# A change to a kernel

A Trainium2 kernel in Tile. Each change is traced through the code before it is run; then its result is given, and at the end why.

## The inputs

From the reference program:

~~~python
D_MODEL = 1024
BATCH = 1
SEQ = 512
DEPTH = 2
HEAD_DIM = 64
ROPE_DIMS = HEAD_DIM // 4
ROPE_THETA = 500000.0
Q_BLOCK = 128
CONV_W = 3
CONV_WIDTH = 512
DIFF_HEADS = 4
DIFF_V_DIM = 2 * HEAD_DIM
NSA_HEADS = 8
NSA_GROUPS = 2
NSA_HPG = NSA_HEADS // NSA_GROUPS
CMP_BLOCK = 32
CMP_STRIDE = 16
SEL_BLOCK = 64
SEL_TOPK = 16
N_LOCAL_SEL = 2
WINDOW = 512
PHI_HIDDEN = 128
BRANCH_WIDTH = 512
N_BRANCHES = 3
D_FF = 2816
ALPHA = (2 * DEPTH) ** 0.25
BETA = (8 * DEPTH) ** -0.25
LN_EPS = 1e-5
NEG = -1e30
BIG = 1e30
COL_SIZES = (CONV_WIDTH, CONV_WIDTH, CONV_WIDTH,
             DIFF_HEADS * 2 * HEAD_DIM, DIFF_HEADS * 2 * HEAD_DIM, DIFF_HEADS * DIFF_V_DIM,
             NSA_HEADS * HEAD_DIM, 6 * NSA_GROUPS * HEAD_DIM, N_BRANCHES * NSA_HEADS,
             N_BRANCHES * D_MODEL)
D_IN = sum(COL_SIZES)
SPLIT_POINTS = tuple(int(c) for c in np.cumsum(COL_SIZES)[:-1])
N_MIXERS = 2
N_A_LAYERS = (DEPTH + 1) // 2
N_B_LAYERS = DEPTH // 2
RMS_EPS = 1e-6
def setup_inputs(seed=0):
    out = dict(first_inputs(seed))
    for name, value in second_inputs(seed + 1).items():
        if name != "x":
            out[name + "_2"] = value
    return out
def setup_inputs(seed=0):
    import zlib
    import numpy as np
    out = dict(_drawn_inputs(seed))
    spreads = {}
    factors = {'diff_lambda': 2.957,
     'diff_subln': 6.569,
     'ffn_conv_b': 3.234,
     'a_gate_b_2': 8.0,
     'b_w1_2': 8.0,
     'b_w2_2': 8.0,
     'b_a0_2': 3.055,
     'b_a1_2': 3.023,
     'b_a2_2': 3.154,
     'b_gn_b_2': 8.0,
     'nsa_cmp_pos': 4.416,
     'a_conv_b_2': 3.256,
     'a_b_out_2': 3.48}
    for name, (base, spread) in spreads.items():
        noise = np.random.default_rng([zlib.crc32(name.encode()), seed]).standard_normal(out[name].shape)
        drawn = base * np.exp(spread * noise) if base else spread * noise
        out[name] = __import__('jax').numpy.asarray(drawn.astype(out[name].dtype))
    for name, factor in factors.items():
        out[name] = (out[name] * factor).astype(out[name].dtype)
    return out
~~~

## The kernel

This version passes the check below. Parts that the changes do not touch are left out, as marked.

~~~python
import math
from contextlib import ExitStack, contextmanager
import numpy as np
import concourse.bass as bass
import concourse.tile as tile
from concourse import mybir
F32 = mybir.dt.float32
F32R = mybir.dt.float32r
I32 = mybir.dt.int32
AF = mybir.ActivationFunctionType
OP = mybir.AluOpType
AX = mybir.AxisListType
S = 512
D = 1024
NT = 4
KC = 8
FF = 2816
NF = 22
LN_EPS = 1e-5
ALPHA = 4.0 ** 0.25
NEG = -1e30
class Rows:
    def __init__(self, tiles, n):
        self.tiles, self.n = tiles, n
    def __getitem__(self, i):
        p, t, s = i
        return self.tiles[t // self.n].rearrange("p (a w) -> p a w", a=self.n)[p, t % self.n, s]
NOSYNC = mybir.DependencyInfo(mybir.DependencyClass.NoSync, mybir.DependencyReason.DATA)
LEADS = dict(ffn=(0, 22, 1), cross=(0, 1, 2), mlp=(0, 1, 2), lru=(8, 9))
KAP = 0.5 * math.exp(-0.5)
NCH = 8
RMS_EPS = 1e-6
ROW_G, ROW_BOUT, ROW_MEM, ROW_GN = 10, 22, 23, 24
MAGIC = 1597463007.0
LAM_INIT = [0.8 - 0.6 * math.exp(-0.3 * l) for l in range(2)]
NSA_C, DIFF_C, GATE_C = 3072, 1536, 4376
def t_units(w):
    k, m = w.shape
    return np.ascontiguousarray(
        w.reshape(k // 128, 128, m // 128, 128).transpose(2, 1, 0, 3)).reshape(m // 128, 128, k)
def n_units(w, cb=512):
    k, m = w.shape
    return np.ascontiguousarray(
        w.reshape(k // 256, 2, 128, m // cb, cb).transpose(3, 0, 2, 1, 4)).reshape(-1, 128, 2 * cb)
def col(v):
    return np.ascontiguousarray(np.asarray(v).reshape(-1, 128).T)
HP = np.concatenate([np.arange(h * 64, h * 64 + 64) for h in (0, 4, 1, 5, 2, 6, 3, 7)])
class Cols:
    def __init__(self):
        self.parts, self.off, self.n = [], {}, 0
    def add(self, name, a):
        self.off[name] = (self.n, a.shape[1])
        self.parts.append(a)
        self.n += a.shape[1]
    def array(self):
        return np.ascontiguousarray(np.concatenate(self.parts, axis=1))
# ... lines 57 to 77 left out
def rwkv_consts():
    c = Cols()
    c.add("scan", np.tile((np.arange(256) % 64 != 0).astype(np.float32)[None, :], (128, 1)))
# ... lines 81 to 108 left out
def layout(p):
# ... lines 110 to 115 left out
    for l in range(2):
        rows.append(np.concatenate([p["diff_lambda"][l].reshape(-1), np.tile(p["diff_subln"][l], 4),
# ... lines 118 to 164 left out
class Core:
    def __init__(self, ctx, tc, I, out, coff, voff):
        self.tc, self.nc, self.I, self.out = tc, tc.nc, I, out
        nc = tc.nc
        P = lambda n: ctx.enter_context(tc.tile_pool(name=n, bufs=1))
# ... lines 170 to 172 left out
        self.ps = ctx.enter_context(tc.tile_pool(name="ps", bufs=1, space=bass.MemoryType.PSUM))
        self.dr = ctx.enter_context(tc.tile_pool(name="dr", bufs=1, space=bass.MemoryType.DRAM))
# ... lines 175 to 177 left out
        self.cst = self.gb.tile([128, nco], F32, name="cst")
        self.vec = self.sb.tile([128, nve], F32, name="vec")
        nc.sync.dma_start(self.cst, I["cst"])
        nc.gpsimd.dma_start(self.vec, I["vec"])
        self.ident = self.c("ident")
        self.ident_r = self.sb.tile([128, 128], F32R, name="ident_r")
        self.mask_r = self.sb.tile([128, 128], F32R, name="mask_r")
# ... lines 185 to 187 left out
    def c(self, n):
        o, w = self.coff[n]
        return self.cst[:, o:o + w]
    def v(self, n, j=None):
        o, w = self.voff[n]
        return self.vec[:, o:o + w] if j is None else self.vec[:, o + j:o + j + 1]
    def t(self, shape, tag, bufs, dt=F32, name=None):
        return self.sb.tile(shape, dt, tag=tag, bufs=self.cfg.get(tag, bufs), name=name or tag)
    def g(self, shape, tag, bufs, dt=F32, name=None):
        return self.gb.tile(shape, dt, tag=tag, bufs=bufs, name=name or tag)
    @contextmanager
    def phase(self, which="sb", **cfg):
        old = getattr(self, which), self.cfg
        self.nph += 1
        with self.tc.tile_pool(name=f"{which}{self.nph}", bufs=1, reuse_waits="tile") as p:
            setattr(self, which, p)
            if which == "sb":
                self.cfg = cfg
            yield
            setattr(self, which, old[0])
            self.cfg = old[1]
    def late(self, ins):
        return self.tc.keep_in_program_order(ins)
    def banks(self, n):
        return [self.bank("mm") for _ in range(min(n, 3))] + [self.bank("av") for _ in range(n - 3)]
    def bank(self, tag):
        return self.ps.tile([128, 512], F32, tag=tag, bufs={"mm": 3, "av": 1, "sc": 2, "tr": 2}[tag], name=tag)
    def row(self, i, w=1024, o=0, tag=None):
        if tag:
            t = self.t([128, w], tag, 1, name="row")
        elif self.nb is not None:
            t = self.nb.tile([128, w], F32, tag="row", bufs=3, name="row")
        else:
            t = self.t([128, w], "pp", 3, name="row")
        self.row_dma(t, i, w, o)
        return t
    def row_dma(self, t, i, w, o):
        src = self.I["rows"]
        self.late(self.nc.sync.dma_start(t, bass.AP(tensor=src.tensor, offset=src.offset + i * 1024 + o,
                                                    ap=[[0, 128], [1, w]])))
    def W(self, name, u):
        nc = self.nc
        w = self.I[name].shape[2]
        st = self.wp.tile([128, w], F32, tag="wst", bufs=2, name="wst")
        nc.sync.dma_start(st, self.I[name][u])
        hi = self.wp.tile([128, w], F32R, tag="whi", bufs=4, name="whi")
        lo = self.wp.tile([128, w], F32R, tag="wlo", bufs=3, name="wlo")
        nc.scalar.activation(hi, st, AF.Copy)
        nc.gpsimd.tensor_sub(lo, st, hi.bitcast(F32))
        return hi, lo
    def mm3(self, out, lh, ll, rh, rl, start, stop):
        mm = self.nc.tensor.matmul
        mm(out, lh, rh, start=start, stop=False)
        mm(out, lh, rl, start=False, stop=False)
        return mm(out, ll, rh, start=False, stop=stop)
    def split(self, hi, lo, src, scale=1.0):
        nc = self.nc
        nc.scalar.activation(hi, src, AF.Copy, scale=scale)
        if scale == 1.0:
            nc.vector.tensor_sub(lo, src, hi.bitcast(F32))
        else:
            nc.vector.scalar_tensor_tensor(lo, src, scale, hi.bitcast(F32), op0=OP.mult, op1=OP.subtract)
    def lead(self, name, us, xT):
        w = [self.W(name, u) for u in us]
        pss = [self.bank("mm") for _ in us]
        for t in range(2):
            ts = slice(t * 256, t * 256 + 256)
            for (hi, lo), ps in zip(w, pss):
                for k in range(8):
                    s = slice(k * 128, k * 128 + 128)
                    self.mm3(ps[:, ts], hi[:, s], lo[:, s], xT[k][0][:, ts], xT[k][1][:, ts], k == 0, k == 7)
        for u, ps in zip(us, pss):
            self.led[name, u] = ps
    def tmm(self, name, u, xT, n=512):
        if (name, u) in self.led:
            return self.led.pop((name, u))
        hi, lo = self.W(name, u)
        ps = self.bank("mm")
        nk = hi.shape[1] // 128
        for k in range(nk):
            s = slice(k * 128, k * 128 + 128)
            self.mm3(ps[:, :n], hi[:, s], lo[:, s], xT[k][0], xT[k][1], k == 0, k == nk - 1)
        return ps
    def nmm(self, name, u0, xT, evac, cb=512, nk=8, tail=1, toks=NT, t0=0, tag="mm"):
        pss = self.banks(toks) if tag == "mm" else [self.bank(tag) for _ in range(toks)]
        nu = nk // 2
# ... lines 274 to 304 left out
        for _ in range(iters):
# ... lines 306 to 309 left out
    def rs1(self, v, n=1.0):
        nc = self.nc
        y = self.g([128, 1], "rsq", 12)
        h = self.g([128, 1], "rsq", 12)
        b = self.g([128, 1], "rsq", 12)
        nc.vector.tensor_scalar(y.bitcast(I32), v.bitcast(I32), -0.5, MAGIC + 0.5 * math.log2(n) * 2 ** 23,
                                op0=OP.mult, op1=OP.add)
        nc.vector.tensor_scalar(h, v, -0.5 / n, None, op0=OP.mult)
        for _ in range(3):
            nc.vector.scalar_tensor_tensor(b, y, h, y, op0=OP.mult, op1=OP.mult)
            nc.vector.scalar_tensor_tensor(y, b, 1.5, y, op0=OP.add, op1=OP.mult)
        return y
    def to_T(self, src, xT, t):
        nc = self.nc
        ts = slice(t * 128, t * 128 + 128)
        for b in range(2):
            ps = self.bank("tr")
            for k in range(4):
                kk = (4 * b + k) * 128
                nc.tensor.transpose(ps[:, k * 128:k * 128 + 128], src[:, kk:kk + 128], self.ident)
            p3 = ps.rearrange("p (k t) -> p k t", k=4)
            self.split(xT[0][:, 4 * b:4 * b + 4, ts], xT[1][:, 4 * b:4 * b + 4, ts], p3)
    def big(self, shape, dt=F32R, name="big"):
        return self.g(shape, "big", 4, dt, name)
    def rows(self, name, n=1):
        return Rows([self.g([128, 1024], "x4", 4, name=name) for _ in range(4)], n)
    def newT(self):
        return self.big([128, KC, S], name="xTh"), self.big([128, KC, S], name="xTl")
    def pairs(self, T):
        return [(T[0][:, k, :], T[1][:, k, :]) for k in range(KC)]
    def pair(self, tag):
        return [self.t([128, S], tag, 8, F32R, n) for n in ("ph", "pl")]
    def ln_half(self, x, t, cb, st):
        if cb == 0:
            st[t] = self.g([128, 2, 6], "bst", 4)
        self.nc.vector.bn_stats(st[t][:, cb, :], x[:, t, cb * 512:cb * 512 + 512])
# ... lines 346 to 353 left out
        hs = [x[:, t, i * 512:i * 512 + 512] for i in range(2)]
# ... lines 355 to 381 left out
    def mixer(self, l, xT, x, xsrc):
# ... lines 383 to 388 left out
            def ev(t, ps, cb=cb):
                nc.scalar.activation(zkv[:, t, cb * 396:cb * 396 + 396], ps, AF.Copy)
            self.nmm(f"wkv{l}", cb * 4, xT, ev, cb=396)
        def evq(t, ps):
            nc.scalar.activation(zq[:, t, :], ps, AF.Copy)
# ... lines 394 to 397 left out
        V = [self.t([128, NT, 128], "k", 8, name="V") for _ in range(2)]
# ... lines 399 to 423 left out
        for a in range(2):
            KK = self.t([128, 2, 528], "pp", 3, name="KK")
# ... lines 426 to 506 left out
        for j in range(4):
            av = self.bank("av")
            c32 = slice(j * 32, j * 32 + 32)
            for kind in range(2):
                PT = []
# ... lines 512 to 548 left out
            def evd(t, ps, cb=cb):
                nc.scalar.activation(zd[:, t, cb * 512:cb * 512 + 512], ps, AF.Copy)
# ... lines 551 to 554 left out
        for w_, lst, tag, scale in ((0, dq, "q", 0.125), (1, dk, "k", 1.0)):
# ... lines 556 to 564 left out
        def evv(t, ps):
            nc.scalar.activation(dv[:, t, :], ps, AF.Copy)
# ... lines 567 to 580 left out
        for h in range(4):
# ... lines 582 to 596 left out
            PT = self.transpose_P(P0)
# ... lines 598 to 630 left out
            def evo(t, ps, cb=cb):
                s = slice(cb * 512, cb * 512 + 512)
                nc.vector.scalar_tensor_tensor(x[:, t, s], x[:, t, s], ALPHA, ps, op0=OP.mult, op1=OP.add)
                self.ln_half(x, t, cb, st)
                if cb == 1:
                    self.ln_fin(x, t, st, g, b, xT2)
# ... lines 637 to 661 left out
    def softmax(self, qh, ql, kh, kl):
        nc = self.nc
        P = self.t([128, 1280], "pp", 3, name="P")
# ... lines 665 to 679 left out
    def transpose_P(self, P):
# ... lines 681 to 698 left out
        return out
    def ffn(self, l, x, xT, last):
        nc = self.nc
        groups = [range(0, 8), range(8, 16), range(16, 22)]
        hs = {}
# ... lines 704 to 768 left out
    def load_x(self):
        nc = self.nc
        x = self.rows("x")
        xT = self.newT()
        for t in range(NT):
            nc.sync.dma_start(x[:, t, :], self.I["x"][t * 128:t * 128 + 128, :])
            self.to_T(x[:, t, :], xT, t)
        return x, self.pairs(xT)
    def square(self, src, ss, i):
        j = self.nb.tile([128, 512], F32, tag="junk", bufs=1, name="junk")
        self.nc.scalar.activation(j[:, :src.shape[1]], src, AF.Square, accum_out=ss[:, i:i + 1])
    def rms(self, ss, n, eps):
        v = self.g([128, 1], "rsq", 12)
        self.nc.vector.tensor_scalar(v, ss[:, 0:1], ss[:, 1:2], n * eps, op0=OP.add, op1=OP.add)
        return self.rs1(v, n)
    def pre_norm(self, x, t, g, work, sink):
        nc = self.nc
        ss = self.nb.tile([128, 2], F32, tag="ss2", bufs=10, name="ss")
# ... lines 787 to 792 left out
        dg = self.nb.tile([128, 128], F32, tag="dg", bufs=2, name="dg")
        nc.vector.tensor_scalar(dg, self.ident, rs, None, op0=OP.mult)
# ... lines 795 to 805 left out
    def post(self, x, t, work, ss):
        rs = self.rms(ss, D, RMS_EPS)
        for i in range(2):
            s = slice(i * 512, i * 512 + 512)
            self.nc.vector.scalar_tensor_tensor(x[:, t, s], work[i], rs, x[:, t, s], op0=OP.mult, op1=OP.add)
    def workset(self):
        return [[self.nb.tile([128, 512], F32, tag="work", bufs=8, name="work") for _ in range(2)] for _ in range(NT)]
    def out_proj(self, name, yT, x, post_g, pre_g, sink, bias=None):
# ... lines 814 to 818 left out
        ss = [self.nb.tile([128, 2], F32, tag="ss2", bufs=10, name="ss") for _ in range(NT)]
        todo = []
        for cb in range(2):
            def ev(t, ps, cb=cb):
                s = slice(cb * 512, cb * 512 + 512)
                if bo is None:
                    self.square(ps, ss[t], cb)
                    nc.vector.tensor_mul(work[t][cb], ps, gp[:, s])
                else:
                    nc.vector.tensor_add(work[t][cb], ps, bo[:, s])
                    self.square(work[t][cb], ss[t], cb)
                    nc.gpsimd.tensor_mul(work[t][cb], work[t][cb], gp[:, s])
                if cb == 1:
                    self.post(x, t, work[t], ss[t])
                    self.pre_norm(x, t, gn, work[t], sink)
# ... lines 834 to 841 left out
    def mem_tiles(self, i):
        nc = self.nc
        mT = [[self.t([128, 2, 256], "pt", 9, F32R, "memT") for _ in range(2)] for _ in range(4)]
        if i == 0:
# ... lines 846 to 868 left out
            self.memd = self.dr.tile([8, 128, 512], F32, name="memd")
# ... lines 870 to 876 left out
    def mem_proj(self, i, mk):
        nc = self.nc
        tmp = lambda n: self.t([128, 512], "tmp", 5, name=n)
        kd = self.dr.tile([128, KC, 256], F32, name=f"kd{i}")
        vd = self.dr.tile([2, 128, D], F32, name=f"vd{i}")
# ... lines 882 to 890 left out
            def ev(t, ps, cb=cb):
                st = tmp("vst")
                nc.scalar.activation(st, ps, AF.Copy)
                nc.sync.dma_start(vd[t][:, cb * 512:cb * 512 + 512], st)
            self.nmm(f"wcv{i}", 4 * cb, mk, ev, toks=2)
    def mem_kv(self, i):
# ... lines 897 to 899 left out
        V = self.big([128, 2, 2, D], name="memv")
# ... lines 901 to 908 left out
    def cross(self, i, x, xT, kv, post_g, pre_g):
# ... lines 910 to 918 left out
        for h in range(4):
            P = self.t([128, NT, 256], "pp", 3, name="Pc")
# ... lines 921 to 935 left out
            PT = []
# ... lines 937 to 953 left out
    def mlp(self, i, x, xT, post_g, pre_g, sink):
        nc = self.nc
        groups = [range(6 * a, min(32, 6 * a + 6)) for a in range(6)]
        hs = {}
        def up(j):
            ps = self.tmm(f"wmu{i}", j, xT)
            r = self.t([128, 512], "tmp", 5, name="relu")
            nc.scalar.activation(r, ps, AF.Relu)
            nc.vector.tensor_mul(r, r, ps)
            hs[j] = self.pair("qk"[j % 2])
            self.split(hs[j][0], hs[j][1], r)
        work = self.workset()
        ss = [self.nb.tile([128, 2], F32, tag="ss2", bufs=10, name="ss") for _ in range(NT)]
# ... lines 967 to 1019 left out
        nc.scalar.activation(s, s, AF.Exp, scale=-1.0)
# ... lines 1021 to 1088 left out
    def rwkv(self, x, hn, xsrc):
# ... lines 1090 to 1092 left out
        K = self.rk = {}
# ... lines 1094 to 1101 left out
        nc.vector.tensor_scalar(om, self.vec[:, o:o + 48], -1.0, 1.0, op0=OP.mult, op1=OP.add)
        four = lambda name, dt=F32: self.g([128, 1024], "x4", 4, dt, name)
        K["M"], K["A"] = four("M"), four("A")
        K["wa"], K["g"] = ([a[:, 0:512], a[:, 512:1024]] for a in (four("wa", F32R), four("hg", F32R)))
        iv, K["sel2"] = K["M"][64:80, 0:512], K["A"][64:80].rearrange("p (c m) -> p c m", c=8)
        nc.gpsimd.dma_start(K["sel2"], self.I["sel2"])
        K["iv"] = iv
        b = [self.big([128, KC, S], F32R, f"mx{i}") for i in range(3)]
        b3 = hn.rearrange("p k s -> p (k s)")
        q = lambda a, i, n: a[:, i * 512:(i + n) * 512]
        E = self.t([128, 2048], "wse", 1)
        K["nws"] = 0
        def mix(j, k):
            m = self.t([128, 512], "ea", 4, name="mix")
            nc.scalar.activation(m, hn[:, k, :], AF.Copy, scale=om[:, 8 * j + k:8 * j + k + 1])
            nc.vector.scalar_tensor_tensor(m[:, 1:], hn[:, k, :S - 1], self.v(f"mu{j}", k), m[:, 1:],
                                           op0=OP.mult, op1=OP.add)
            return m
        def mixT(j, out, ks, a, o):
            for i, k in enumerate(ks):
                m = mix(j, k)
                out.append((a[:, o + 2 * i, :], a[:, o + 2 * i + 1, :]))
                self.split(*out[-1], m)
        def raw(name):
            w = self.wp.tile([128, 1024], F32, tag="wst", bufs=2, name="wraw")
            nc.sync.dma_start(w, self.I[name][0])
            return w
        K["kr"] = [[self.rp.tile([128, 2, 256], F32, tag="rk", bufs=16, name="kr") for _ in range(8)]
                   for _ in range(2)]
        def evac(m, i, ps):
            for h in range(2):
                nc.scalar.activation(K["kr"][h][m][:, i, :], ps[:, h * 256:h * 256 + 256], AF.Copy)
        mk, mr, mv = [], [], []
        mixT(2, mk, range(4), b[0], 0)
        mixT(2, mk, range(4, 8), b[1], 0)
        ss = self.bank("sc")
        self.lead_k("wrk", range(3), mk)
        w = raw("wrwa")
        hid = self.bank("av")
        for m in range(8):
            ps = self.tmm("wrk", m, mk)
            evac(m, 0, ps)
            sq = self.t([128, 512], "ksq", 1)
            nc.scalar.activation(sq, ps, AF.Square, scale=self.v("kk", m))
            nc.tensor.matmul(ss[64:80], sel[:, m, :], sq, start=m == 0, stop=m == 7)
            for k in range(2 * m - 6, 2 * m - 4) if 3 <= m <= 6 else ():
                for h, j in ((0, 1), (1, 4)):
                    nc.tensor.matmul(hid[64 * h:64 * h + 64], w[:, k * 128 + 64 * h:k * 128 + 64 * h + 64],
                                     mix(j, k), start=k == 0, stop=k == 7)
            if m == 3:
                mixT(0, mr, range(4), b[2], 0)
        f = self.t([128, S], "ea", 4, name="hidf")
        nc.scalar.activation(f[0:64], hid[0:64], AF.Tanh)
        nc.scalar.activation(f[64:128], hid[64:128], AF.Copy)
        self.split(K["wa"][0], K["wa"][1], f)
        mixT(0, mr, range(4, 8), b[0], 0)
        sv = self.t([128, S], "ea", 4, name="sv")[64:80]
        nc.vector.tensor_scalar(sv, ss[64:80], 1e-30, None, op0=OP.max)
        self.rsqrt_w(iv, sv, S)
        nc.vector.tensor_scalar(iv, iv, 1e12, None, op0=OP.min)
        b1 = self.big([128, 4096], F32, "ws")
        K["ws"] = [(q(E, i, 1), q(b1, 2 * i, 2)) for i in range(4)] + [
            (q(b3, 4, 1), q(b3, 0, 2)), (q(b3, 5, 1), q(b3, 2, 2))]
        st = {}
        late = []
        def prep(cs, h, end=False, tag="tr"):
            for c in cs:
                st[c, h] = self.rwkv_prep(c, h, tag)
                if late:
                    self.rwkv_chunks(late.pop())
                late.append(st[c, h])
            if end:
                self.rwkv_chunks(late.pop())
# ... lines 1175 to 1180 left out
        ps = self.bank("mm")
# ... lines 1182 to 1184 left out
        nc.scalar.activation(f, ps, AF.Tanh, scale=0.5)
# ... lines 1186 to 1189 left out
        vd = K["v"] = self.dr.tile([S, D], F32, name="vd")
        un = lambda u: [st[c, u // 2] for c in range(u % 2 * 4, u % 2 * 4 + 4)]
        def inverse1(u):
            self.rwkv_inverse1(u, un(u))
        def vproj(cb, t0, toks, tag="mm"):
            def ev(t, ps):
                v = self.t([128, 512], "ea", 4, name="v")
                nc.scalar.activation(v, ps, AF.Copy)
                nc.sync.dma_start(vd[t * 128:t * 128 + 128, cb * 512:cb * 512 + 512], v)
            xT = [(a[:, t0 * 128:], b_[:, t0 * 128:]) for a, b_ in mv]
            self.nmm("wrv", 4 * cb, xT, ev, toks=toks, t0=t0, tag=tag)
        K["S"] = [None] * 8
        oT = [[None] * 8 for _ in range(2)]
        def post(u):
            q0, h = u % 2 * 4, u // 2
            oT[h][q0:q0 + 4] = self.rwkv_post(q0, h, un(u))
        def steps(u):
            self.rwkv_inverse2(u, un(u))
            self.rwkv_steps(u % 2 * 4, u // 2, un(u))
        inverse1(0)
        vproj(0, 0, 4)
        prep((4, 5), 0, False, "sc")
        vproj(1, 0, 4)
        b0, b2 = self.big([128, 4096], F32, "ws"), self.big([128, 4096], F32, "ws")
        K["ws"] += [(q(b0, 0, 1), q(b3, 6, 2)),
                    (q(b0, 3, 1), q(b0, 1, 2)), (q(b0, 6, 1), q(b0, 4, 2)), (q(b0, 7, 1), q(b2, 0, 2)),
                    (q(b2, 4, 1), q(b2, 2, 2)), (q(b2, 7, 1), q(b2, 5, 2))]
        prep((6, 7), 0, True, "sc")
        steps(0)
        inverse1(1)
        prep(range(4), 1, True, "sc")
        steps(1)
        inverse1(2)
        post(0)
        prep(range(4, 8), 1, True, "sc")
        steps(2)
        inverse1(3)
        post(1)
        steps(3)
# ... lines 1229 to 1234 left out
    def lead_k(self, name, us, xT):
        w = [self.W(name, u) for u in us]
        pss = [self.bank("mm") for _ in us]
        for k in range(8):
            s = slice(k * 128, k * 128 + 128)
            for (hi, lo), ps in zip(w, pss):
                self.mm3(ps, hi[:, s], lo[:, s], xT[k][0], xT[k][1], k == 0, k == 7)
        for u, ps in zip(us, pss):
            self.led[name, u] = ps
    def rsqrt_w(self, y, v, n):
        nc = self.nc
        p = v.shape[0]
        b = self.t([128, n], "ea", 4, name="rb")[64:64 + p]
        nc.vector.tensor_scalar(y.bitcast(I32), v.bitcast(I32), -0.5, MAGIC, op0=OP.mult, op1=OP.add)
        for _ in range(3):
            nc.vector.tensor_mul(b, y, v)
            nc.vector.scalar_tensor_tensor(b, b, -0.5, y, op0=OP.mult, op1=OP.mult)
            nc.vector.scalar_tensor_tensor(y, b, 1.5, y, op0=OP.add, op1=OP.mult)
    def in_turn(self, ins, prev):
        self.tc.add_manual_dep(ins.ins, prev.ins.name, NOSYNC, reason="accumulations in one bank")
    def W2(self, name, u):
        nc = self.nc
        st, hi, lo = (self.t([128, 128], "w2", 9, dt, n) for dt, n in ((F32, "w2s"), (F32R, "w2h"), (F32R, "w2l")))
        nc.sync.dma_start(st, self.I[name][u])
        nc.scalar.activation(hi, st, AF.Copy)
        nc.gpsimd.tensor_sub(lo, st, hi.bitcast(F32))
        return hi, lo
    def rwkv_prep(self, c, h, tag):
        nc, K = self.nc, self.rk
        mm = nc.tensor.matmul
        cc = lambda nm: K[nm][:, c:c + 1]
        ch = lambda ap: ap.rearrange("p (n s) -> p n s", n=4)
        ts = slice(h * 256, h * 256 + 256)
        hi, lo = self.W2("wrl", c)
        bk, gg = K["ws"][K["nws"] % 12]
        K["nws"] += 1
        BK = bk.rearrange("p (n a s) -> p n a s", n=4, a=2)
        BN = bk.rearrange("p (n s) -> p n s", n=4)
        G = gg.rearrange("p (u n s) -> p u n s", u=2, n=4)
        tw, L, Pm, ta = (gg[:, i * 256:i * 256 + 256] for i in range(4))
        kr = K["kr"][h][c]
        k, r = kr[:, 0, :], kr[:, 1, :]
        r0, r1 = slice(0, 64), slice(64, 128)
        wa = [w[:, ts] for w in K["wa"]]
# ... lines 1279 to 1281 left out
        prev = self.mm3(pa, hi[r1], lo[r1], wa[0][r1], wa[1][r1], True, True)
        nc.scalar.activation(tw, pw, AF.Tanh, scale=0.5, bias=cc("w0h"))
        nc.scalar.activation(ta, pa, AF.Tanh, scale=0.5, bias=cc("a0h"))
        nc.vector.tensor_scalar(tw, tw, 1.0, None, op0=OP.add)
        nc.vector.tensor_tensor_scan(L, K["scan"], tw, 0.0, op0=OP.mult, op1=OP.add)
        nc.gpsimd.tensor_sub(tw, L, tw)
        nc.scalar.activation(tw, tw, AF.Exp, scale=-KAP)
        nc.scalar.activation(Pm, L, AF.Exp, scale=-KAP)
        nc.scalar.activation(L, L, AF.Exp, scale=KAP)
        PC = self.t([128, 4], "PC", 9)
        nc.vector.tensor_copy(PC, ch(Pm)[:, :, 63])
        self.in_turn(mm(ib[:, 0:256], K["sel2"][:, c, :], K["iv"][:, ts], start=True, stop=True), prev)
        nk = self.t([128, 256], "eb", 4, name="nk")
        nc.vector.scalar_tensor_tensor(nk, k, cc("nkk"), ib[:, 0:256], op0=OP.mult, op1=OP.mult)
# ... lines 1296 to 1303 left out
        for p in range(2):
            nc.vector.tensor_mul(BK[:, p::2, p, :], ch(ta)[:, p::2], ch(L)[:, p::2])
        nc.vector.scalar_tensor_tensor(ta, r, self.v("rk", c), ta, op0=OP.mult, op1=OP.mult)
        nc.gpsimd.tensor_mul(r, r, Pm)
        return dict(c=c, kr=kr, BK=BK, bk=bk, BN=BN, G=G, PC=PC, ta=ta,
                    M=gg.rearrange("q (u x c) -> q u x c", u=4, x=2))
    def rwkv_chunks(self, s):
        nc, K = self.nc, self.rk
        mm = nc.tensor.matmul
        BK, G, kr = s["BK"], s["G"], s["kr"]
        flat = lambda ap: ap.rearrange("p a b -> p (a b)")
        tp = self.bank("tr")
        for t in range(2):
            mm(tp[:, 2 * t:2 * t + 2], s["ta"][:, t * 128:t * 128 + 128], self.hsel, start=True, stop=True)
        bon = s["bon"] = self.t([128, 2, 2], "bon", 9)
        nc.scalar.activation(bon, tp[:, 0:4].rearrange("p (t h) -> p t h", t=2), AF.Copy)
        for g in range(2):
            rr = slice(64 * g, 64 * g + 64)
            ps = self.bank("tr")
            for n in range(4):
                mm(ps[:, n * 128:n * 128 + 128], flat(BK[rr, n]), kr[rr, :, n * 64:n * 64 + 64],
                   start=True, stop=True)
            p3, mk = ps.rearrange("p (n s) -> p n s", n=4), K["gmask"].unsqueeze(1).to_broadcast([128, 4, 128])
            if g == 0:
                nc.vector.tensor_mul(G[:, g], p3, mk)
            else:
                nc.scalar.activation(G[:, g], p3, AF.Copy)
                nc.gpsimd.tensor_mul(G[:, g], G[:, g], mk)
        for n in range(4):
            nc.tensor.transpose(tp[:, n * 128:n * 128 + 128], flat(BK[:, n]), self.ident)
        nc.scalar.activation(s["bk"], tp, AF.Copy)
    def rwkv_inverse1(self, u, sts):
        nc, K = self.nc, self.rk
        md = self.dr.tile([32, 64, 64], F32, name=f"md{u}")
        ad = self.dr.tile([32, 32, 32], F32, name=f"ad{u}")
        eng = nc.sync
        for i, s in enumerate(sts):
            for p in range(2):
                u0, o = 64 * (1 - p), (i * 2 + p) * 4
                eng.dma_start(md[o:o + 4].rearrange("u s t -> s u t"), s["M"][u0:u0 + 64, :, p, 0:64])
        M, A = (K[nm][0:64].rearrange("p (s t) -> p s t", s=32) for nm in "MA")
        tmp = self.t([128, 256], "itmp", 1)[0:64]
        half = lambda b: slice(32 * b, 32 * b + 32)
        for b in range(2):
            eng.dma_start(M[half(b)], md[:, half(b), half(b)])
        e = nc.vector
        e.memset(K["A"][0:64], 0.0)
# ... lines 1351 to 1354 left out
            e.tensor_tensor(t3, M[:, s, s + 1:].unsqueeze(2).to_broadcast([64, n, m]),
                            A[:, s, 0:m].unsqueeze(1).to_broadcast([64, n, m]), op=OP.mult)
            e.tensor_tensor(A[:, s + 1:, 0:m], A[:, s + 1:, 0:m], t3, op=OP.add)
        nc.scalar.activation(M, A.rearrange("p t s -> p s t"), AF.Copy)
        eng.dma_start(ad, A[0:32])
        for b in range(2):
            eng.dma_start(md[:, half(b), half(b)], M[half(b)])
        for i, s in enumerate(sts):
            A = s["A"] = self.t([128, 4, 32], "A11", 4)
            for p in range(2):
                u0, o = 64 * (1 - p), (i * 2 + p) * 4
                eng.dma_start(A[u0:u0 + 32], ad[o:o + 4].rearrange("u s t -> s u t"))
                eng.dma_start(s["M"][u0:u0 + 64, :, p, 0:64], md[o:o + 4].rearrange("u s t -> s u t"))
    def rwkv_inverse2(self, u, sts):
        nc = self.nc
        mm = nc.tensor.matmul
        ps = self.bank("sc")
        Z = self.t([128, 512], "ea", 4, name="Z").rearrange("p (i u s) -> p i u s", i=4, u=4)
        p4 = ps.rearrange("p (i u s) -> p i u s", i=4, u=4)
        for p in range(2):
            lo_, hi_ = slice(64 * (1 - p), 64 * (1 - p) + 32), slice(64 * (1 - p) + 32, 64 * (1 - p) + 64)
            for i, s in enumerate(sts):
                for u in range(4):
                    mm(p4[hi_, i, u], s["M"][lo_, u, p, 32:64], s["A"][lo_, u], start=True, stop=True)
            nc.scalar.activation(Z[hi_], p4[hi_], AF.Copy)
        for p in range(2):
            lo_, hi_ = slice(64 * (1 - p), 64 * (1 - p) + 32), slice(64 * (1 - p) + 32, 64 * (1 - p) + 64)
            for i, s in enumerate(sts):
                for u in range(4):
                    mm(p4[lo_, i, u], Z[hi_, i, u], s["M"][hi_, u, p, 32:64], start=True, stop=True)
                nc.vector.tensor_copy(s["M"][lo_, :, p, 32:64], p4[lo_, i])
    def rwkv_steps(self, q0, h, sts):
        nc, K = self.nc, self.rk
        banks, last_mm = self.banks(4), {}
        hs2 = [slice(64 * g, 64 * g + 64) for g in range(2)]
        v4 = K["v"][h * 256:h * 256 + 256].rearrange("(t h s) d -> h s t d", h=2, s=64)
        for s in sts:
            c = s["c"]
            UV = s["UV"] = self.t([128, 4, 128], "uv", 4)
            for g in range(2):
                nc.sync.dma_start(UV[64 * g:64 * g + 64, g::2, :], v4[g][:, :, c * 128:c * 128 + 128])
        def mm(i, *a, **kw):
            ins = nc.tensor.matmul(*a, **kw, skip_group_check=True)
            if i in last_mm:
                self.in_turn(ins, last_mm[i])
            last_mm[i] = ins
        for n in range(4):
            p = n % 2
            ns = slice(n * 64, n * 64 + 64)
            vr, ur = slice(64 * p, 64 * p + 64), slice(64 * (1 - p), 64 * (1 - p) + 64)
            last = h == 1 and n == 3
            for i, s in enumerate(sts):
                c, kr, BN, G, PC = s["c"], s["kr"], s["BN"], s["G"], s["PC"]
                UV = s["UV"][:, n, :]
                S0 = K["S"][c]
                Rp, Up, Sp, Yp = (banks[i][:, 128 * j:128 * j + 128] for j in range(4))
                if S0 is not None:
                    mm(i, Rp[ur], kr[:, 0, ns], S0, start=True, stop=False)
                for g, hs in enumerate(hs2):
                    mm(i, Rp[ur, hs], G[vr, g, n, 0:64], UV[vr, hs], start=S0 is None, stop=True)
                R = self.t([128, 128], "R", 6)
                nc.scalar.activation(R[ur], Rp[ur], AF.Copy)
                for g, hs in enumerate(hs2):
                    mm(i, Up[ur, hs], G[ur, g, n, 0:64], R[ur, hs], start=True, stop=True)
                nc.scalar.activation(UV[ur], Up[ur], AF.Copy)
                if not last:
                    if S0 is not None:
                        mm(i, Sp, self.ident, S0, start=True, stop=False)
                    mm(i, Sp, BN[:, n], UV, start=S0 is None, stop=True)
                    S2 = K["S"][c] = self.t([128, 128], "SC", 8) if n == 3 else self.t([128, 128], "SB", 6)
                    nc.gpsimd.memset(S2, 0.0)
                    for hs in hs2:
                        nc.scalar.activation(S2[hs, hs], Sp[hs, hs], AF.Copy, scale=PC[hs, n:n + 1])
                if S0 is not None:
                    mm(i, Yp[vr], kr[:, 1, ns], S0, start=True, stop=False)
                for g, hs in enumerate(hs2):
                    mm(i, Yp[vr, hs], G[:, g, n, 64:128], UV[:, hs], start=S0 is None, stop=True)
                if p:
                    nc.vector.tensor_copy(BN[:, n // 2, :], Yp)
        for s in sts:
            s["Y"], vb = s["BN"][:, 0:2, :], s["BN"][:, 2:4, :]
            s["vb"] = vb
            v4 = vb.rearrange("p t (h d) -> p t h d", h=2)
            for g in range(2):
                rr = slice(64 * g, 64 * g + 64)
                nc.gpsimd.tensor_tensor(v4[rr], s["UV"][rr, g::2, :].rearrange("p t (h d) -> p t h d", h=2),
                                        s["bon"][rr].unsqueeze(3).to_broadcast([64, 2, 2, 64]), op=OP.mult)
    def rwkv_post(self, q0, h, sts):
        nc, K = self.nc, self.rk
        b4 = lambda ap: ap.unsqueeze(2).to_broadcast([128, 4, 64])
        f = lambda nm: self.t([128, 256], "eb", 4, name=nm)
        ts = slice(h * 256, h * 256 + 256)
        mean, var = self.t([128, 16], "sm16", 4), self.t([128, 16], "sm16", 4)
# ... lines 1448 to 1459 left out
        for i, s in enumerate(sts):
# ... lines 1461 to 1474 left out
            oT = self.rp.tile([128, 2, 256], F32R, tag="rk", bufs=16, name="oT")
# ... lines 1476 to 1479 left out
P_OFF = [0, 128, 384, 768]
def build(tc, I, out, coff, voff, stop=None, start=None):
    with ExitStack() as ctx:
# ... lines 1483 to 1486 left out
        def dump():
            for t in range(NT):
                nc.sync.dma_start(out[t * 128:t * 128 + 128, :], x[:, t, :])
        for l in (range(2) if start is None else ()):
# ... lines 1491 to 1498 left out
            if l == 0:
                spill = k.dr.tile([S, D], F32, name="spill")
# ... lines 1501 to 1503 left out
        def pre(row, sink):
            work = k.workset()
            gr = k.row(row)
            for t in range(NT):
                k.pre_norm(x, t, gr, work[t], sink)
        def cross_mlp(i, xT, last_row, sink):
            with k.phase(q=8, k=8, pp=2, pt=4, tmp=2):
                kv = k.mem_kv(i)
                xT = k.cross(i, x, xT, kv, ROW_G + 6 * i + 3, ROW_G + 6 * i + 4)
            if stop == f"xb{i}":
                return
            with k.phase(q=10, k=10, tmp=4):
                k.mlp(i, x, xT, ROW_G + 6 * i + 5, last_row, sink)
        if start != "xc0":
            with k.phase("nb"):
                T = k.newT()
# ... lines 1520 to 1533 left out
        spill = k.dr.tile([S, D], F32, name="spill2")
        for t in range(NT):
            nc.sync.dma_start(spill[t * 128:t * 128 + 128, :], x[:, t, :])
        with k.phase("rp"):
            with k.phase():
                x, oT = k.rwkv(x, hn, spill)
            with k.phase("nb"):
                T = k.newT()
# ... lines 1542 to 1549 left out
def kernel(**inputs):
    import concourse.bacc as bacc
    from concourse.bass_utils import run_bass_kernel_spmd
    arrays, coff, voff = layout({n: np.asarray(a) for n, a in inputs.items()})
    nc = bacc.Bacc("TRN2", target_bir_lowering=False, num_devices=1)
    aps = {n: nc.dram_tensor("in_" + n, a.shape, mybir.dt.from_np(a.dtype), kind="ExternalInput").ap()
           for n, a in arrays.items()}
    out = nc.dram_tensor("out_0", (S, D), F32, kind="ExternalOutput").ap()
    with tile.TileContext(nc, schedule_with_timeline_sim=True) as tc:
        build(tc, aps, out, coff, voff)
    r = run_bass_kernel_spmd(nc, [{"in_" + n: a for n, a in arrays.items()}], core_ids=[0])
    return np.asarray(r.results[0]["out_0"]).reshape(1, S, D)
~~~

## The check

Each version is built for the chip and then run in the instruction-level simulator with its race detector on. The run must end, and the outputs must be finite and agree with the reference within bounds. A version can fail by a data race, a semaphore race, a deadlock, NaN or inf, wrong values, a read of memory that it has not written, or a refusal by the build. The simulator fills memory that was never written with NaN and refuses most reads of bytes that still belong to an earlier tile. Tile gives a tile its slot at its first write; tiles of one tag take their slots in the order in which the code first writes them, while other ready work may be reordered; a deadlock over slots is found when the kernel is built.

## Change 1, to the kernel above

~~~diff
--- before.py
+++ after.py
@@ -1109,8 +1109,11 @@
         b = [self.big([128, KC, S], F32R, f"mx{i}") for i in range(3)]
         b3 = hn.rearrange("p k s -> p (k s)")
         q = lambda a, i, n: a[:, i * 512:(i + n) * 512]
-        E = self.t([128, 2048], "wse", 1)
-        K["nws"] = 0
+        E = [self.t([128, 2048], "wse", 2) for _ in range(2)]
+        K["SB"] = [[self.t([128, 128], "SB", 16) for _ in range(2)] for _ in range(8)]
+        for p in K["SB"]:
+            for a in p:
+                nc.gpsimd.memset(a, 0.0)
         def mix(j, k):
             m = self.t([128, 512], "ea", 4, name="mix")
             nc.scalar.activation(m, hn[:, k, :], AF.Copy, scale=om[:, 8 * j + k:8 * j + k + 1])
@@ -1160,8 +1163,7 @@
         self.rsqrt_w(iv, sv, S)
         nc.vector.tensor_scalar(iv, iv, 1e12, None, op0=OP.min)
         b1 = self.big([128, 4096], F32, "ws")
-        K["ws"] = [(q(E, i, 1), q(b1, 2 * i, 2)) for i in range(4)] + [
-            (q(b3, 4, 1), q(b3, 0, 2)), (q(b3, 5, 1), q(b3, 2, 2))]
+        K["ws"] = [(E[0], b1), (E[1], b3)]
         st = {}
         late = []
         def prep(cs, h, end=False, tag="tr"):
@@ -1208,15 +1210,13 @@
             self.rwkv_steps(u % 2 * 4, u // 2, un(u))
         inverse1(0)
         vproj(0, 0, 4)
-        prep((4, 5), 0, False, "sc")
+        prep(range(4, 8), 0, True, "sc")
         vproj(1, 0, 4)
         b0, b2 = self.big([128, 4096], F32, "ws"), self.big([128, 4096], F32, "ws")
-        K["ws"] += [(q(b0, 0, 1), q(b3, 6, 2)),
-                    (q(b0, 3, 1), q(b0, 1, 2)), (q(b0, 6, 1), q(b0, 4, 2)), (q(b0, 7, 1), q(b2, 0, 2)),
-                    (q(b2, 4, 1), q(b2, 2, 2)), (q(b2, 7, 1), q(b2, 5, 2))]
-        prep((6, 7), 0, True, "sc")
+        K["ws"] += [(q(b2, 0, 4), b0), (E[0], b1)]
+        K["UV"] = q(b2, 4, 4)
+        inverse1(1)
         steps(0)
-        inverse1(1)
         prep(range(4), 1, True, "sc")
         steps(1)
         inverse1(2)
@@ -1266,8 +1266,8 @@
         ch = lambda ap: ap.rearrange("p (n s) -> p n s", n=4)
         ts = slice(h * 256, h * 256 + 256)
         hi, lo = self.W2("wrl", c)
-        bk, gg = K["ws"][K["nws"] % 12]
-        K["nws"] += 1
+        bk, gg = K["ws"][2 * h + c // 4]
+        bk, gg = bk[:, c % 4 * 512:c % 4 * 512 + 512], gg[:, c % 4 * 1024:c % 4 * 1024 + 1024]
         BK = bk.rearrange("p (n a s) -> p n a s", n=4, a=2)
         BN = bk.rearrange("p (n s) -> p n s", n=4)
         G = gg.rearrange("p (u n s) -> p u n s", u=2, n=4)
@@ -1288,7 +1288,7 @@
         nc.scalar.activation(tw, tw, AF.Exp, scale=-KAP)
         nc.scalar.activation(Pm, L, AF.Exp, scale=-KAP)
         nc.scalar.activation(L, L, AF.Exp, scale=KAP)
-        PC = self.t([128, 4], "PC", 9)
+        PC = self.t([128, 4], "PC", 12)
         nc.vector.tensor_copy(PC, ch(Pm)[:, :, 63])
         self.in_turn(mm(ib[:, 0:256], K["sel2"][:, c, :], K["iv"][:, ts], start=True, stop=True), prev)
         nk = self.t([128, 256], "eb", 4, name="nk")
@@ -1315,7 +1315,7 @@
         tp = self.bank("tr")
         for t in range(2):
             mm(tp[:, 2 * t:2 * t + 2], s["ta"][:, t * 128:t * 128 + 128], self.hsel, start=True, stop=True)
-        bon = s["bon"] = self.t([128, 2, 2], "bon", 9)
+        bon = s["bon"] = self.t([128, 2, 2], "bon", 12)
         nc.scalar.activation(bon, tp[:, 0:4].rearrange("p (t h) -> p t h", t=2), AF.Copy)
         for g in range(2):
             rr = slice(64 * g, 64 * g + 64)
@@ -1337,12 +1337,16 @@
         md = self.dr.tile([32, 64, 64], F32, name=f"md{u}")
         ad = self.dr.tile([32, 32, 32], F32, name=f"ad{u}")
         eng = nc.sync
-        for i, s in enumerate(sts):
+        G = K["ws"][u][1].rearrange("q (u x c) -> q u x c", u=16, x=2)
+        for i in range(2):
             for p in range(2):
-                u0, o = 64 * (1 - p), (i * 2 + p) * 4
-                eng.dma_start(md[o:o + 4].rearrange("u s t -> s u t"), s["M"][u0:u0 + 64, :, p, 0:64])
+                u0, o = 64 * (1 - p), 16 * p + 8 * i
+                eng.dma_start(md[o:o + 8].rearrange("u s t -> s u t"), G[u0:u0 + 64, 8 * i:8 * i + 8, p, 0:64])
         M, A = (K[nm][0:64].rearrange("p (s t) -> p s t", s=32) for nm in "MA")
         tmp = self.t([128, 256], "itmp", 1)[0:64]
+        if u==0:
+            dg=self.dr.tile([128,4096],F32,name="mdgA")
+            nc.sync.dma_start(dg, K["ws"][u][1])
         half = lambda b: slice(32 * b, 32 * b + 32)
         for b in range(2):
             eng.dma_start(M[half(b)], md[:, half(b), half(b)])
@@ -1355,82 +1359,89 @@
             e.tensor_tensor(t3, M[:, s, s + 1:].unsqueeze(2).to_broadcast([64, n, m]),
                             A[:, s, 0:m].unsqueeze(1).to_broadcast([64, n, m]), op=OP.mult)
             e.tensor_tensor(A[:, s + 1:, 0:m], A[:, s + 1:, 0:m], t3, op=OP.add)
+        eng.dma_start(ad, A[0:32])
         nc.scalar.activation(M, A.rearrange("p t s -> p s t"), AF.Copy)
-        eng.dma_start(ad, A[0:32])
         for b in range(2):
             eng.dma_start(md[:, half(b), half(b)], M[half(b)])
-        for i, s in enumerate(sts):
-            A = s["A"] = self.t([128, 4, 32], "A11", 4)
-            for p in range(2):
-                u0, o = 64 * (1 - p), (i * 2 + p) * 4
-                eng.dma_start(A[u0:u0 + 32], ad[o:o + 4].rearrange("u s t -> s u t"))
-                eng.dma_start(s["M"][u0:u0 + 64, :, p, 0:64], md[o:o + 4].rearrange("u s t -> s u t"))
+        A = K["A11"] = self.t([128, 16, 32], "A11", 1)
+        for p in range(2):
+            u0, o = 64 * (1 - p), 16 * p
+            eng.dma_start(A[u0:u0 + 32], ad[o:o + 16].rearrange("u s t -> s u t"))
+        for p in range(2):
+            u0, o = 64 * (1 - p), 16 * p
+            eng.dma_start(G[u0:u0 + 64, :, p, 0:64], md[o:o + 16].rearrange("u s t -> s u t"))
     def rwkv_inverse2(self, u, sts):
-        nc = self.nc
+        nc, K = self.nc, self.rk
         mm = nc.tensor.matmul
-        ps = self.bank("sc")
-        Z = self.t([128, 512], "ea", 4, name="Z").rearrange("p (i u s) -> p i u s", i=4, u=4)
-        p4 = ps.rearrange("p (i u s) -> p i u s", i=4, u=4)
+        ps = self.bank("av")
+        Z = self.t([128, 512], "ea", 4, name="Z").rearrange("p (u s) -> p u s", u=16)
+        p4 = ps.rearrange("p (u s) -> p u s", u=16)
+        G = K["ws"][u][1].rearrange("q (u x c) -> q u x c", u=16, x=2)
+        hf = lambda p: (slice(64 * (1 - p), 64 * (1 - p) + 32), slice(64 * (1 - p) + 32, 64 * (1 - p) + 64))
         for p in range(2):
-            lo_, hi_ = slice(64 * (1 - p), 64 * (1 - p) + 32), slice(64 * (1 - p) + 32, 64 * (1 - p) + 64)
-            for i, s in enumerate(sts):
-                for u in range(4):
-                    mm(p4[hi_, i, u], s["M"][lo_, u, p, 32:64], s["A"][lo_, u], start=True, stop=True)
+            lo_, hi_ = hf(p)
+            for i in range(16):
+                mm(p4[hi_, i], G[lo_, i, p, 32:64], K["A11"][lo_, i], start=True, stop=True)
             nc.scalar.activation(Z[hi_], p4[hi_], AF.Copy)
         for p in range(2):
-            lo_, hi_ = slice(64 * (1 - p), 64 * (1 - p) + 32), slice(64 * (1 - p) + 32, 64 * (1 - p) + 64)
-            for i, s in enumerate(sts):
-                for u in range(4):
-                    mm(p4[lo_, i, u], Z[hi_, i, u], s["M"][hi_, u, p, 32:64], start=True, stop=True)
-                nc.vector.tensor_copy(s["M"][lo_, :, p, 32:64], p4[lo_, i])
+            lo_, hi_ = hf(p)
+            for i in range(16):
+                mm(p4[lo_, i], Z[hi_, i], G[hi_, i, p, 32:64], start=True, stop=True)
+            nc.vector.tensor_copy(G[lo_, :, p, 32:64], p4[lo_])
+        if u==0:
+            self.dg2=self.dr.tile([128,4096],F32,name="mdgB")
+            nc.sync.dma_start(self.dg2, K["ws"][u][1])
+            self.dz=self.dr.tile([128,512],F32,name="mdz")
+            nc.sync.dma_start(self.dz, Z.rearrange("p u s -> p (u s)"))
     def rwkv_steps(self, q0, h, sts):
         nc, K = self.nc, self.rk
-        banks, last_mm = self.banks(4), {}
+        banks, last_mm = [self.bank("mm") for _ in range(2)], {}
         hs2 = [slice(64 * g, 64 * g + 64) for g in range(2)]
         v4 = K["v"][h * 256:h * 256 + 256].rearrange("(t h s) d -> h s t d", h=2, s=64)
-        for s in sts:
+        for i, s in enumerate(sts):
             c = s["c"]
-            UV = s["UV"] = self.t([128, 4, 128], "uv", 4)
+            UV = s["UV"] = K["UV"][:, i * 512:i * 512 + 512].rearrange("p (n s) -> p n s", n=4)
             for g in range(2):
                 nc.sync.dma_start(UV[64 * g:64 * g + 64, g::2, :], v4[g][:, :, c * 128:c * 128 + 128])
         def mm(i, *a, **kw):
             ins = nc.tensor.matmul(*a, **kw, skip_group_check=True)
-            if i in last_mm:
-                self.in_turn(ins, last_mm[i])
-            last_mm[i] = ins
+            if i // 2 in last_mm:
+                self.in_turn(ins, last_mm[i // 2])
+            last_mm[i // 2] = ins
         for n in range(4):
             p = n % 2
             ns = slice(n * 64, n * 64 + 64)
             vr, ur = slice(64 * p, 64 * p + 64), slice(64 * (1 - p), 64 * (1 - p) + 64)
             last = h == 1 and n == 3
+            S0 = [K["S"][s["c"]] for s in sts]
+            Yp, Rp = ([banks[i // 2][:, (2 * (i % 2) + j) * 128:(2 * (i % 2) + j) * 128 + 128] for i in range(4)]
+                      for j in range(2))
+            R = []
             for i, s in enumerate(sts):
-                c, kr, BN, G, PC = s["c"], s["kr"], s["BN"], s["G"], s["PC"]
-                UV = s["UV"][:, n, :]
-                S0 = K["S"][c]
-                Rp, Up, Sp, Yp = (banks[i][:, 128 * j:128 * j + 128] for j in range(4))
-                if S0 is not None:
-                    mm(i, Rp[ur], kr[:, 0, ns], S0, start=True, stop=False)
+                if S0[i] is not None:
+                    mm(i, Rp[i][ur], s["kr"][:, 0, ns], S0[i], start=True, stop=False)
                 for g, hs in enumerate(hs2):
-                    mm(i, Rp[ur, hs], G[vr, g, n, 0:64], UV[vr, hs], start=S0 is None, stop=True)
-                R = self.t([128, 128], "R", 6)
-                nc.scalar.activation(R[ur], Rp[ur], AF.Copy)
+                    mm(i, Rp[i][ur, hs], s["G"][vr, g, n, 0:64], s["UV"][vr, n, hs], start=S0[i] is None, stop=True)
+                R.append(self.t([128, 128], "R", 6))
+                nc.scalar.activation(R[i][ur], Rp[i][ur], AF.Copy)
+            for i, s in enumerate(sts):
                 for g, hs in enumerate(hs2):
-                    mm(i, Up[ur, hs], G[ur, g, n, 0:64], R[ur, hs], start=True, stop=True)
-                nc.scalar.activation(UV[ur], Up[ur], AF.Copy)
-                if not last:
-                    if S0 is not None:
-                        mm(i, Sp, self.ident, S0, start=True, stop=False)
-                    mm(i, Sp, BN[:, n], UV, start=S0 is None, stop=True)
-                    S2 = K["S"][c] = self.t([128, 128], "SC", 8) if n == 3 else self.t([128, 128], "SB", 6)
-                    nc.gpsimd.memset(S2, 0.0)
-                    for hs in hs2:
-                        nc.scalar.activation(S2[hs, hs], Sp[hs, hs], AF.Copy, scale=PC[hs, n:n + 1])
-                if S0 is not None:
-                    mm(i, Yp[vr], kr[:, 1, ns], S0, start=True, stop=False)
+                    mm(i, Rp[i][ur, hs], s["G"][ur, g, n, 0:64], R[i][ur, hs], start=True, stop=True)
+                nc.scalar.activation(s["UV"][ur, n], Rp[i][ur], AF.Copy)
+            for i, s in enumerate(sts if not last else ()):
+                if S0[i] is not None:
+                    mm(i, Rp[i], self.ident, S0[i], start=True, stop=False)
+                mm(i, Rp[i], s["BN"][:, n], s["UV"][:, n], start=S0[i] is None, stop=True)
+                S2 = K["S"][s["c"]] = K["SB"][s["c"]][n % 2]
+                for hs in hs2:
+                    nc.scalar.activation(S2[hs, hs], Rp[i][hs, hs], AF.Copy, scale=s["PC"][hs, n:n + 1])
+            for i, s in enumerate(sts):
+                if S0[i] is not None:
+                    mm(i, Yp[i][vr], s["kr"][:, 1, ns], S0[i], start=True, stop=False)
                 for g, hs in enumerate(hs2):
-                    mm(i, Yp[vr, hs], G[:, g, n, 64:128], UV[:, hs], start=S0 is None, stop=True)
+                    mm(i, Yp[i][vr, hs], s["G"][:, g, n, 64:128], s["UV"][:, n, hs], start=S0[i] is None, stop=True)
                 if p:
-                    nc.vector.tensor_copy(BN[:, n // 2, :], Yp)
+                    nc.vector.tensor_copy(s["BN"][:, n // 2, :], Yp[i])
         for s in sts:
             s["Y"], vb = s["BN"][:, 0:2, :], s["BN"][:, 2:4, :]
             s["vb"] = vb
~~~

### Trace

1. Hunks, in order.
 - rwkv setup: `E` becomes two "wse" tiles of [128, 2048]. `K["SB"]` is 16 tiles of [128, 128], each memset once. `nws` goes.
 - `K["ws"]` becomes one (bk, gg) pair per unit.
 - Schedule: chunks 4 to 7 of half 0 are prepared before `vproj(1, 0, 4)`. b2 and b0 serve unit 2, E[0] and b1 are reused for unit 3, and `K["UV"]` is the upper half of b2. `inverse1(1)` moves above `steps(0)`.
 - rwkv_prep: slices by `2 * h + c // 4`.
 - "PC" and "bon" go from 9 to 12 slots.
 - rwkv_inverse1: md order is 16p + 4·chunk + u. A dump `mdgA` is added, and the `ad` store moves above the M copy. One "A11" tile of [128, 16, 32] is kept in `K["A11"]`.
 - rwkv_inverse2: bank "av", 16-wide loops, dumps `mdgB` and `mdz`.
 - rwkv_steps: two "mm" banks, each shared by two chunks. Rp serves R, U and S.

2. Workspace indices. For c=0, h=0: pair 0, bk columns 0 to 511, gg columns 0 to 1023. For c=2: bk 1024 to 1535, gg 2048 to 3071. For c=7, h=1: pair 3, bk 1536 to 2047, gg 3072 to 4095. The extents are 2048 and 4096, so nothing runs over. `un(u)` gives c from `u % 2 * 4` with h=`u // 2`, which is pair u. The indices agree.

3. Does unit 3 overwrite unit 0 too soon? E[0] and b1 are written again by `prep(range(4, 8), 1, ...)`, which stands after `post(0)`, the last printed consumer of unit 0's Y and vb. Tile orders the write after those reads. The first preparation of unit 0 is in partly left-out lines (1175 to 1180), and the old 6-entry list with (4,5) next shows it covers c=0 to 3.

4. Space. "wse" adds 8 KiB and "SB" grows from 3 to 8 KiB. "SC" (4 KiB) and "uv" (8 KiB) vanish, and "A11" stays at 2 KiB (4 × 512 B against 1 × 2048 B). The net is about +1 KiB plus six small tiles. The total cannot be formed from the printed lines.

5. State tiles. For c=0, h=0: n=0 writes SB[0][0], n=1 reads it and writes SB[0][1], n=3 writes SB[0][1]. At h=1, n=0 reads SB[0][1] and writes SB[0][0]. Only diagonal blocks `S2[hs, hs]` are written, so the off-diagonal blocks keep the memset's 0.0. The removed per-step memset is covered.

6. PSUM in rwkv_steps. Chunks 0 and 1 share bank 0: chunk 0's Rp at columns 0 to 127, Yp 128 to 255, chunk 1's at 256 to 511. Could a start by chunk 1 clear chunk 0's open group? By the Trainium skill's page on PSUM, such a start clears the has_written bits over the whole bank on the quadrants written. Here `in_turn` chains on `i // 2`, so TensorE receives the bank's matmuls in code order. Each chunk's group (S0 product, then the two g products) is finished before the next chunk's start. U overwrites R only after `nc.scalar.activation(R[i][ur], Rp[i][ur], AF.Copy)`, and S follows the UV copy. Tile tracks those reads, so no partial sum is lost.

7. inverse1 shapes. `G[u0:u0 + 64, 8 * i:8 * i + 8, p, 0:64]` is [64, 8, 64], and `md[o:o + 8]` rearranged is the same. o takes 0, 8, 16, 24 and covers 32. G is "q (u x c)" with u=16, x=2, c=128, matching the per-chunk u=4 view, entry 4·chunk + u. `ad` is stored from `A[0:32]` before M is rewritten, and M is other bytes. The dump `mdgA` reads all of b1, whose four 1024-column blocks were fully written by `G[:, g]` for g=0,1. That read is covered.

8. Which A11 does `steps(0)` read? `inverse1(0)` sets `K["A11"]` to the first tile. `inverse1(1)` now runs before `steps(0)` and executes `A = K["A11"] = self.t([128, 16, 32], "A11", 1)`. `steps(0)` calls `rwkv_inverse2(0, ...)`, whose matmul takes `G[lo_, i, p, 32:64]` of unit 0 with `K["A11"][lo_, i]`, now unit 1's block. Formerly each chunk held its own `s["A"]`. The off-diagonal inverse of unit 0 is therefore built from another unit's data, finite but wrong, on every schedule. Later calls pair up: `steps(1)` uses unit 1, and `inverse1(2)`, `inverse1(3)` each precede their own steps with no other inverse1 between. No slot deadlock arises, because the first A11 tile simply has no reader.

9. The dumps in inverse2, u=0. `mdgB` reads b1 in full, which is written. `mdz` reads `Z.rearrange("p u s -> p (u s)")`, all 128 partitions. Who writes Z? `nc.scalar.activation(Z[hi_], p4[hi_], AF.Copy)` only. For p=0, `hf(0)` gives lo_=64..95, hi_=96..127. For p=1, lo_=0..31, hi_=32..63. Written: 32..63 and 96..127. Partitions 0..31 and 64..95 of this tile are never written.
 The matmuls touch only `Z[hi_, i]`, so without the dump the gap is harmless. With it, the DMA reads 64 partitions × 2048 B that this tile never wrote. Z is tag "ea" with 4 slots, already used by the mix, hidf, sv and v tiles, so those bytes still belong to an earlier tile. No memset of Z is printed, and inverse2 is printed in full.

10. Other operands of inverse2. The final `tensor_copy` moves [32, 16, 32] from PSUM to G on the same partitions lo_, legal for VectorE. Bank "av" has one slot. The earlier tile hid ended at the Tanh and Copy, and `nmm` calls with four tokens also take it in turn. Steps no longer holds it, so no cycle shows.

11. Weighing. Two certain faults stand: the read of Z's unwritten quarters by the `mdz` store (step 9), and the wrong A11 in unit 0 (step 8). The `mdz` store executes inside unit 0's inverse2, long before any output is compared, and the simulator refuses such a read when it occurs. The wrong values would show only at the end. The forecast is a refused read of stale memory, with wrong values behind it.

Verdict before the run: it reads memory that it has not written, or goes out of bounds (chance of passing: 2 in 100).

### Result

The version read memory that it had not written, or went out of bounds.

~~~text
RuntimeError: Attempt to read data for sbuf tensor Z_23269 (id: 3106) accessed memory that's potentially conflicting with
  - v_23154 (line 195, 
~~~

## Trying a fix

Step 9 found it: `Z_23269` is the tile that the `mdz` store reads on all 128 partitions, and `v_23154` (line 195, cut there) is an earlier "ea" tile. Only Z's written quarters may be stored. Step 8's lost `A11` needs mending too.

~~~diff
--- before.py
+++ after.py
@@ -1364,8 +1364,5 @@
         for b in range(2):
             eng.dma_start(md[:, half(b), half(b)], M[half(b)])
-        A = K["A11"] = self.t([128, 16, 32], "A11", 1)
-        for p in range(2):
-            u0, o = 64 * (1 - p), 16 * p
-            eng.dma_start(A[u0:u0 + 32], ad[o:o + 16].rearrange("u s t -> s u t"))
+        K["ad", u] = ad
         for p in range(2):
             u0, o = 64 * (1 - p), 16 * p
@@ -1379,4 +1376,7 @@
         G = K["ws"][u][1].rearrange("q (u x c) -> q u x c", u=16, x=2)
         hf = lambda p: (slice(64 * (1 - p), 64 * (1 - p) + 32), slice(64 * (1 - p) + 32, 64 * (1 - p) + 64))
+        K["A11"] = self.t([128, 16, 32], "A11", 1)
+        for p in range(2):
+            nc.sync.dma_start(K["A11"][hf(p)[0]], K["ad", u][16 * p:16 * p + 16].rearrange("u s t -> s u t"))
         for p in range(2):
             lo_, hi_ = hf(p)
@@ -1393,5 +1393,7 @@
             nc.sync.dma_start(self.dg2, K["ws"][u][1])
             self.dz=self.dr.tile([128,512],F32,name="mdz")
-            nc.sync.dma_start(self.dz, Z.rearrange("p u s -> p (u s)"))
+            for p in range(2):
+                hi_ = hf(p)[1]
+                nc.sync.dma_start(self.dz[hi_], Z[hi_].rearrange("p u s -> p (u s)"))
     def rwkv_steps(self, q0, h, sts):
         nc, K = self.nc, self.rk
~~~

The store now reads partitions 32 to 63 and 96 to 127, which the two activations write. `A11` is loaded from each unit's own `ad` inside `rwkv_inverse2`, so `inverse1(1)` cannot replace unit 0's block, and one slot still suffices, with no added SBUF. The `ad` tiles must outlive the moved call. The main risk is a later fault in `rwkv_steps` or in left-out lines that the early stop hid. A pass is more likely than not. Chance of passing: 75 in 100.

The patched version passed the check.

The pass confirms that storing only the written quarters of `Z` ends the refused read, and it agrees with loading `A11` per unit; neither repair was tested alone, and the patched version was not run on a chip. The patch cures both faults. It gives up the early load: `A11` is now fetched inside `rwkv_inverse2`, and the other quarters of `mdz` stay unwritten. The early `inverse1(1)` and all three dumps remain.

## Why change 1 failed

The rule that decides is the check's own: most reads of bytes that still belong to an earlier tile are refused, this store's among them. Before the change no line read `Z` whole; the matmuls took `Z[hi_, i, u]`, on partitions that the two activations had written.

The shared `K["A11"]` is a separate fault, of names: Tile orders accesses to tiles, but a Python name gives the tile bound to it last. Before the change each chunk kept its own `s["A"]`.

On a chip the store would copy stale bytes into a DRAM tile `mdz` that no printed line reads, so that read by itself only meets the checker's objection (not run). The lost `A11` block would give wrong numbers on a chip too.

The trace in hindsight. Step 9 decided it, and the first run's message bears it out. Step 8's second fault follows from the code; the first run stopped before showing it, and the patched version mends it together with the first, so no run shows it alone.

Step 6 is false in its columns: in `Yp, Rp = (...)` the first list is built with j = 0 and the second with j = 1, so chunk 0's `Yp` has columns 0 to 127 and its `Rp` 128 to 255. The swap leaves the step's argument about the groups as it was.

Step 3 rested partly on left-out lines for unit 0's preparation, and step 4 left the space total open; the build's success settles space.

To carry over. When a change adds a read of a whole tile, a debugging store included, list the bytes that are written under that tile's name. Most reads of the others are refused where they still belong to an earlier tile.
